# A change to a kernel

A Trainium2 kernel in Tile. Each change is traced through the code before it is run; then its result is given, and at the end why.

## The inputs

From the reference program:

~~~python
D_MODEL = 1024
BATCH = 1
SEQ = 256
DEPTH = 2
HEAD_DIM = 64
D_MIX = D_MODEL
RET_HEADS = 4
GMLP_GROUPS = 4
NSA_HEADS = 8
NSA_KV_HEADS = 2
NSA_GROUP = NSA_HEADS // NSA_KV_HEADS
RET_WIDTH = RET_HEADS * HEAD_DIM
GMLP_WIDTH = GMLP_GROUPS * HEAD_DIM
NSA_WIDTH = NSA_HEADS * HEAD_DIM
KV_WIDTH = NSA_KV_HEADS * HEAD_DIM
N_BRANCH = 3
RET_CHUNK = 128
GMLP_CHUNK = 128
CMP_LEN = 32
CMP_STRIDE = 16
CMP_HIDDEN = 128
SEL_BLOCK = 64
SEL_TOPK = 8
WINDOW = 512
NSA_Q_BLOCK = 64
ROPE_THETA = 10000.0
N_EXPERTS = 16
N_EXPERT_GROUPS = 4
EXPERTS_PER_GROUP = N_EXPERTS // N_EXPERT_GROUPS
EXPERT_TOPK = 2
D_EXPERT = 512
NORM_EPS = 1e-6
NEG_INF = -1e30
FORCE_SCORE = 1e4
IN_SPLITS = (RET_WIDTH, RET_WIDTH, RET_WIDTH, RET_WIDTH, GMLP_WIDTH, GMLP_WIDTH, NSA_WIDTH,
             KV_WIDTH, KV_WIDTH, KV_WIDTH, KV_WIDTH, KV_WIDTH, KV_WIDTH, NSA_HEADS * N_BRANCH)
N_IN = sum(IN_SPLITS)
kernel_name = "hybrid_retention_gmlp_nsa_grouped_moe"
~~~

The reference program's inputs, by name, type and shape:

~~~text
x: float32 [1, 256, 1024]
c: float32 [1, 1024]
positions: int32 [1, 256]
ada_w: float32 [2, 1024, 6144]
ada_b: float32 [2, 6144]
norm_mix_g: float32 [2, 1024]
norm_ffn_g: float32 [2, 1024]
w_in: float32 [2, 1024, 2840]
w_out: float32 [2, 1024, 1024]
ret_norm_g: float32 [2, 4, 64]
gmlp_ln_g: float32 [2, 256]
gmlp_ws: float32 [2, 4, 128, 128]
gmlp_b: float32 [2, 4, 128]
nsa_q_norm_g: float32 [2, 64]
nsa_k_norm_g: float32 [2, 3, 64]
cmp_pe_k: float32 [2, 32, 64]
cmp_pe_v: float32 [2, 32, 64]
cmp_w1_k: float32 [2, 32, 64, 128]
cmp_w2_k: float32 [2, 128, 64]
cmp_w1_v: float32 [2, 32, 64, 128]
cmp_w2_v: float32 [2, 128, 64]
router_w: float32 [1024, 16]
router_b: float32 [16]
moe_w_gate: float32 [2, 16, 1024, 512]
moe_w_up: float32 [2, 16, 1024, 512]
moe_w_down: float32 [2, 16, 512, 1024]
~~~

## The kernel

This version passes the check below. Parts that the changes do not touch are left out, as marked.

~~~python
import contextlib
import numpy as np
import concourse.bass as bass
import concourse.tile as tile
from concourse import mybir
from concourse.masks import make_identity
F32 = mybir.dt.float32
F32R = mybir.dt.float32r
BF16 = mybir.dt.bfloat16
I32 = mybir.dt.int32
AF = mybir.ActivationFunctionType
OP = mybir.AluOpType
AX = mybir.AxisListType
PSUM = bass.MemoryType.PSUM
L = 2
S = 256
NE = 16
CAP = 64
RING = 11
RES = 13
ND = 4
CAB = (((0, 2, 15), (0, 0, 16)), ((2, 4, 4), (0, 2, 8), (2, 4, 15), (0, 0, 16)))
SW = 32
NST = 4
ST0 = 4
HOT = 4
NBIG = 10
CAPS = [CAP] * HOT + [CAP + SW] + [CAP] * (NBIG - HOT - 1) + [SW] * (NE - NBIG)
XGR = (((0, 0, CAP), (1, 64, CAP), (2, 128, CAP), (3, 192, CAP)),
       ((4, 0, CAP), (5, 64, CAP), (6, 128, CAP), ("x", 192, SW)),
       ((7, 0, CAP), (8, 64, CAP), (9, 128, CAP), (10, 192, SW)),
       ((11, 0, SW), (12, 32, SW), (13, 64, SW), (14, 96, SW), (15, 128, SW)))
TB = 1
PEV = ((3,), ())
LK = 2
F1 = True
F2 = False
ENG3 = (mybir.EngineType.PE, mybir.EngineType.Activation, mybir.EngineType.DVE, mybir.EngineType.Pool)
NOVF = 8
OVE = 12
CAB0 = (0, 0)
OFL = True
WARM = (1, 6)
WV = (0, 1, 5)
NPA = ("0011", "0011")
S4P = ("00000000", "01111111")
WP = (3, 3)
TASKV = ((2, 3, 4, 5), (2, 3, 4, 5))
XRA = ((1, 1), (1, 0))
XSV = ((1, 1), (1, 0))
ADB = "D"
LAG = (0, 0, 1, 3)
FIRST = "a0 00 a1 10 a2 20 a3 a4 01 a5 11 a6 21 a7"
RETJ = (0, 1)
EPS = 1e-6
OVF = True
NEG = -1e30
GK = 2.0 * float(np.sqrt(2.0 / np.pi))
TWO_PI = 2.0 * float(np.pi)
C1 = 6.28125
C2 = 0.0019350051879882812
C3 = TWO_PI - C1 - C2
ORDER = ["s3 cmp s5 a01.0 a01.1 a01.2 a01.3 s4 a02.0 a02.1 o1 o0 a02.2 a02.3 a10.0 a10.1 a10.2 a10.3".split(),
         "s0 s1 s2 cmp s3 a11.0 a11.1 s5 a11.2 a11.3 s4 a12.0 a12.1 o1 o0 a12.2 a12.3".split()]
FILL = [["00000000", "00000000", "10101010", "10100000", "00", "21212121", "2222000000000000", 0],
        ["01010101", "01010101", "00000000", "00101010", "00", "10101010", "2222000000000000", 0, "000000000000000000000000"]]
SM = {}
_o = 0
for _n, _w in (("adab", 48), ("gmix", 8), ("gffn", 8), ("pe", 32), ("retg", 2), ("lng", 2),
               ("qkg", 4), ("w2", 128), ("cT", 8)):
    SM[_n] = (_o, _w)
    _o += _w
SMW = _o
def trunk(tc, I, out):
    nc = tc.nc
    P = 128
    V, A, G, T, Y = nc.vector, nc.scalar, nc.gpsimd, nc.tensor, nc.sync
    import contextlib
    ctx = contextlib.ExitStack()
    with ctx:
        cp = ctx.enter_context(tc.tile_pool(name="cp", bufs=1))
        ring = ctx.enter_context(tc.tile_pool(name="ring", bufs=RING))
        ps = ctx.enter_context(tc.tile_pool(name="ps", bufs=8, space=PSUM))
        up = ctx.enter_context(tc.tile_pool(name="up", bufs=1))
        NB = {"b8": 2, "c6": 2, "f4": 3, "t2": 7, "k1": 7, "wh": 5}
        def tl(cls, shape, name, dt=F32):
            return up.tile([P] + shape, dt, tag=cls, name=name, bufs=NB[cls])
        def sml(shape, name, dt=F32, bufs=1):
            return up.tile([P] + shape, dt, tag="s_" + name, name=name, bufs=bufs)
        def bank(tag="W", name="pw"):
            return ps.tile([P, 512], F32, tag=tag if ND else "b", name=name, bufs=(ND if tag == "D" else 8 - ND))
        def slot(src, name="slot"):
            n = src.shape[-1]
            t = ring.tile([P, 2048], F32, tag="slot", name=name)
            Y.dma_start(t[:, :n], src)
            return t
        def slots(src, name="slot"):
            n = src.shape[-1] // 2
            return [slot(src[:, n * i:n * i + n], name) for i in range(2)]
        sm = [cp.tile([P, SMW], F32, name=f"sm{l}") for l in range(L)]
        xT = cp.tile([P, 8, S], F32, name="xT")
        def smv(l, n):
            o, w = SM[n]
            return sm[l][:, o:o + w]
        ident = cp.tile([P, P], F32, name="ident")
        make_identity(nc, ident)
        epsc = cp.tile([P, 3], F32, name="epsc")
        G.memset(epsc[:, 0:1], EPS)
        G.memset(epsc[:, 1:2], 64.0 * EPS)
        G.memset(epsc[:, 2:3], 1.0)
        onesd = cp.tile([P, P], F32, name="onesd")
        G.memset(onesd, 1.0 / 1024)
        def sigm(out, x, scale=-1.0):
            A.activation(out, x, AF.Exp, scale=scale)
            A.activation(out, out, AF.Ln, bias=epsc[:, 2:3])
            A.activation(out, out, AF.Exp, scale=-1.0)
        def gelu(out, x, shape):
            a = tl("t2", shape, "gl")
            A.activation(a, x, AF.Square)
            V.tensor_scalar(a, a, 0.044715, 1.0, op0=OP.mult, op1=OP.add)
            V.tensor_tensor(a, a, x, op=OP.mult)
            sigm(a, a, -GK)
            V.tensor_tensor(out, a, x, op=OP.mult)
        def exp_ln_tables():
            return A.preload_act_table_set("natural_log_exp_and_others")
        exp_ln_tables()
        cb_ = tl("f4", [1024], "cb_")
        A.dma_start(cb_, I["c"].to_broadcast([P, 1024]))
        pi = tl("k1", [S], "pi", I32)
        Y.dma_start(pi, I["pos"].to_broadcast([P, S]))
        fr = cp.tile([P, 2], F32, name="fr")
        Y.dma_start(fr, I["freq"])
        Y.dma_start(xT, I["xT"])
        A.dma_start(sm[0], I["sm"][0])
        sb_ = cp.tile([P, 1024], F32, name="sb_")
        sigm(sb_, cb_)
        V.tensor_tensor(sb_, sb_, cb_, op=OP.mult)
        sT = cp.tile([P, 8], F32, name="sT")
        scol = cp.tile([P, 8, 32], F32, name="scol")
        sel2 = cp.tile([P, 2], F32, name="sel2")
        sigm(sT, smv(0, "cT"))
        V.tensor_tensor(sT, sT, smv(0, "cT"), op=OP.mult)
        V.tensor_copy(scol, sT.unsqueeze(2).to_broadcast([P, 8, 32]))
        for hf in range(2):
            V.tensor_tensor(sel2[:, hf:hf + 1], ident[:, 32 * hf:32 * hf + 1], ident[:, 64 + 32 * hf:65 + 32 * hf], op=OP.add)
        cosT = cp.tile([P, S], F32, name="cosT")
        sinT = cp.tile([P, S], F32, name="sinT")
        ang = tl("k1", [S], "ang")
        V.tensor_copy(ang, pi)
        V.tensor_scalar(ang, ang, fr[:, 0:1], None, op0=OP.mult)
        kf = tl("k1", [S], "kf")
        V.tensor_scalar(kf, ang, 1.0 / TWO_PI, 12582912.0, op0=OP.mult, op1=OP.add)
        V.tensor_scalar(kf, kf, -12582912.0, None, op0=OP.add)
        for cst in (C1, C2, C3):
            V.scalar_tensor_tensor(ang, kf, -cst, ang, op0=OP.mult, op1=OP.add)
        V.tensor_scalar(ang, ang, 3.1415925, -3.1415925, op0=OP.min, op1=OP.max)
        def angles(after):
            with tc.issue_after(after):
                A.activation(sinT, ang, AF.Sin, scale=fr[:, 1:2])
                sin_ = A.activation(cosT, ang, AF.Sin, scale=0.5)
            V.tensor_tensor(cosT, cosT, cosT, op=OP.mult)
            V.tensor_scalar(cosT, cosT, -2.0, 1.0, op0=OP.mult, op1=OP.add)
            with tc.issue_after(sin_.ins):
                return exp_ln_tables()
        mods = [cp.tile([P, 48], F32, name=f"mod{l}") for l in range(L)]
        def load_ada(l, q, s):
            return slots(I["adaw"][l, q, s], "adaslot")
        def ada_half(l, q, k, w):
            d = slice(16 * q + 2 * k, 16 * q + 2 * k + 2)
            mv_, ab_ = mods[l][:, d], smv(l, "adab")[:, d]
            for b in range(2):
                wb = w[:, 1024 * b:1024 * b + 1024]
                V.scalar_tensor_tensor(wb, wb, 1.0, sb_, op0=OP.mult, op1=OP.mult, accum_out=mv_[:, b:b + 1])
            V.tensor_tensor(mv_, mv_, ab_, op=OP.add)
        def ada_tasks(l, v, ws):
            ws = [w for p_ in ws for w in p_]
            if v not in PEV[l]:
                return [lambda k=k: ada_half(l, v // 2, 4 * (v % 2) + k, ws[k]) for k in range(4)]
            st = []
            tag = "W" if v in WV else "D"
            def step(k):
                if k == 0:
                    st.append(bank(tag, "pad"))
                for kk in range(2):
                    for hf in range(2):
                        j = 32 * (2 * kk + hf)
                        T.matmul(st[0][j:j + 32, :], scol[:, 2 * k + kk, :], ws[k][:, 1024 * kk + 512 * hf:1024 * kk + 512 * hf + 512],
                                 start=k == 0, stop=k == 3, skip_group_check=True)
                if k == 3:
                    pc = tl("t2", [512], "pc")
                    A.copy(pc, st[0])
# ... lines 192 to 194 left out
                    V.tensor_tensor(mod(l, v).rearrange("p (h i) -> p h i", h=2), pt[:, :8].rearrange("p (i h) -> p h i", h=2),
                                    smv(l, "adab")[:, 8 * v:8 * v + 8].rearrange("p (h i) -> p h i", h=2), op=OP.add)
            return [lambda k=k: step(k) for k in range(4)]
        def mod(l, v):
            return mods[l][:, v:16:2] if l == 0 and v < 2 else mods[l][:, 8 * v:8 * v + 8]
        def load_s(l, i):
            return slots(I["win4"][l] if i == 5 else I["win"][l, i], "winslot")
        def half(src, i):
            n = src.shape[-1] // 2
            return [slot(src[:, n * i:n * i + n])]
# ... lines 205 to 210 left out
        bo = cp.tile([P, 2, P], F32, name="bo")
# ... lines 212 to 215 left out
        perm = cp.tile([P, P], F32, name="perm")
# ... lines 217 to 220 left out
        kc = cp.tile([P, 16], F32, name="kc")
        capc = cp.tile([P, 16], F32, name="capc")
        identb = cp.tile([P, P], BF16, name="identb")
# ... lines 224 to 228 left out
        trib = cp.tile([P, 2, P], BF16, name="trib")
        V.tensor_copy(trib, tri)
        ub = cp.tile([P, P], BF16, name="ub")
# ... lines 232 to 234 left out
        oneb = cp.tile([P, P], BF16, name="oneb")
        G.memset(oneb, 1.0)
        zb = cp.tile([P, P], BF16, name="zb")
        G.memset(zb, 0.0)
        cm01 = cp.tile([P, 2, 16], F32, name="cm01")
# ... lines 240 to 242 left out
        cmneg = cp.tile([P, 2, 16], F32, name="cmneg")
# ... lines 244 to 246 left out
        hm = cp.tile([P, 4, 2], F32, name="hm")
# ... lines 248 to 252 left out
        iot = cp.tile([P, 2, CAP], F32, name="iot")
# ... lines 254 to 258 left out
        csel = cp.tile([P, 2, 2, 16], F32, name="csel")
# ... lines 260 to 266 left out
        kcr = cp.tile([P, 2, 16], F32, name="kcr")
        G.memset(kcr, 0.0)
        W4 = cp.tile([P, 8, 16], F32, name="W4")
        G.memset(W4, 0.0)
        cu = cp.tile([P, 2, 24], F32, name="cu")
        G.memset(cu, 0.0)
        dec = cp.tile([P, 4, 256], F32, name="dec")
        rw = cp.tile([P, 8, 16], F32, name="rw")
        rb = cp.tile([P, 16], F32, name="rb")
        sel4 = cp.tile([P, 16], F32, name="sel4")
# ... lines 277 to 279 left out
        def tables(after):
            with tc.issue_after(after):
                exp_ln_tables()
        def rms_r(l, src, last=None):
            pm = bank("W", "pm")
            for c in range(8):
                sq = tl("k1", [S], "sq")
                sq_ = A.activation(sq, src[:, c, :], AF.Square)
                T.matmul(pm[:, :S], onesd, sq, start=c == 0, stop=c == 7)
            if last is not None:
                last(sq_.ins)
            r = tl("k1", [S], "r")
            A.activation(r, pm[:, :S], AF.Ln, bias=epsc[:, 0:1])
            A.activation(r, r, AF.Exp, scale=-0.5)
            return r
        def rms(l, gname, vs, vc, src):
            gs = sml([8], "gs", bufs=2)
            V.scalar_tensor_tensor(gs, mod(l, vc), 1.0, smv(l, gname), op0=OP.add, op1=OP.mult)
            r = rms_r(l, src)
            h = tl("b8", [8, S], "h")
            for c in range(8):
                t = tl("k1", [S], "ht")
                V.scalar_tensor_tensor(t, src[:, c, :], gs[:, c:c + 1], r, op0=OP.mult, op1=OP.mult)
                A.activation(h[:, c, :], t, AF.Identity, bias=mod(l, vs)[:, c:c + 1])
            return h
        wc, fl = [0], [0]
        def whl(wv, n):
            hl = tl("wh", [2, 512], "whl", F32R)
            hi, lo = hl[:, 0, :n], hl[:, 1, :n]
            with contextlib.ExitStack() as st:
                for i_ in fence[1:]:
                    st.enter_context(tc.issue_after(i_))
                A.copy(hi, wv)
                wc[0] += 1
                (G if wc[0] % WP[fl[0]] == 0 else V).tensor_tensor(lo, wv, hi.bitcast(F32), op=OP.subtract)
            return hi, lo
        def mm3(o, a, b, start, stop):
            T.matmul(o, a[0], b[0], start=start, stop=False, skip_group_check=True)
            T.matmul(o, a[0], b[1], start=False, stop=False, skip_group_check=True)
            T.matmul(o, a[1], b[0], start=False, stop=stop, skip_group_check=True)
# ... lines 320 to 338 left out
        for l in range(L):
            yy_ = []
            with contextlib.nullcontext():
                for nm in ("yhi", "ylo"):
                    t = ring.tile([P, 8, S], F32R, tag="slot", name=nm)
                    V.tensor_copy(t[:, 0, 0:1], epsc[:, 0:1])
                    yy_.append(t)
            yhi, ylo = yy_
            ld = dict(ld0) if l == 0 else {}
# ... lines 348 to 363 left out
            def fill(n):
                for _ in range(int(n)):
                    if tasks:
                        tasks.pop(0)()
            if True:
                pp = up
# ... lines 370 to 375 left out
                def hchunk(c):
                    if l == 0:
                        ada_half(0, 0, c, a00[c])
                        V.scalar_tensor_tensor(gs[:, c:c + 1], mods[l][:, 2 * c + 1:2 * c + 2], 1.0, smv(l, "gmix")[:, c:c + 1],
                                               op0=OP.add, op1=OP.mult)
                    sh = mod(l, 0)[:, c:c + 1]
                    t = tl("k1", [S], "ht")
                    V.scalar_tensor_tensor(t, xT[:, c, :], gs[:, c:c + 1], r, op0=OP.mult, op1=OP.mult)
                    A.activation(hhi[:, c, :], t, AF.Identity, bias=sh)
                    V.scalar_tensor_tensor(hlo[:, c, :], t, sh, hhi[:, c, :].bitcast(F32), op0=OP.add, op1=OP.subtract)
# ... lines 386 to 388 left out
                def put(k0, n, src):
                    A.copy(yhi[:, k0:k0 + n, :], src)
                    V.tensor_tensor(ylo[:, k0:k0 + n, :], src, yhi[:, k0:k0 + n, :].bitcast(F32), op=OP.subtract)
                qkg = smv(l, "qkg")
                pgs = []
                for i in range(4):
                    t = sml([P], "pg", bufs=3)
                    V.tensor_scalar(t, perm, qkg[:, i:i + 1], None, op0=OP.mult)
                    pgs.append(t)
                wsT = tl("t2", [4, P], "wsT")
                bsv = sml([2, P], "bsv")
                def small_loads(after):
                    with tc.issue_after(after):
                        A.dma_start(wsT, I["ws"][l].rearrange("p (g t) -> p g t", g=4))
                        A.dma_start(bsv, I["bs"][l].rearrange("p (t n) -> p t n", t=2))
                        if l == 0:
                            A.dma_start(dec, I["decay"])
                            A.dma_start(rw, I["rw"])
                            A.dma_start(rb, I["rb"])
                            A.dma_start(sm[1], I["sm"][1])
                    G.affine_select(out=wsT, in_=wsT, compare_op=OP.is_ge,
                                    fill=0.0, base=0, pattern=[[0, 4], [1, P]], channel_multiplier=-1)
                def dz(idx, dst_fn, tag="D"):
                    pz = [bank(tag, "pz") for _ in range(2)]
                    def step(c):
                        w = whl(ld[f"s{idx}"][c // 4][:, 512 * (c % 4):512 * (c % 4) + 512], 512)
                        for t in range(4):
                            d = slice(P * t, P * t + P)
                            mm3(pz[t // 2][:, S * (t % 2):S * (t % 2) + S], (w[0][:, d], w[1][:, d]),
                                (hhi[:, c, :], hlo[:, c, :]), c == 0 and t % 2 == 0, c == 7)
                        if c == 7:
                            for t in range(2):
                                dst_fn(2 * t, pz[t].rearrange("p (u n) -> p u n", u=2))
                    return step
                def tm(idx, n, dst_fn, tag="D"):
                    pz = [bank(tag, "pz") for _ in range(2)]
                    def step(c):
                        w = whl(ld[f"s{idx}"][c // 4][:, n * (c % 4):n * (c % 4) + n], n)
                        for tt in range(2):
                            d = slice(P * tt, P * tt + P)
                            mm3(pz[tt][:, :n], (hhi[:, c, d], hlo[:, c, d]), w, c == 0, c == 7)
                        if c == 7:
                            for tt in range(2):
                                dst_fn(tt, pz[tt])
                    return step
                def run(*steps):
                    for c in range(8):
                        for step in steps:
                            step(c)
# ... lines 438 to 440 left out
                def s0(t, pz):
                    if t == 0:
                        small_loads(A.copy(zkc, pz).ins)
                    else:
                        A.copy(zk, pz)
                        A.activation(sqk, pz, AF.Square)
                qn = tl("f4", [4, S], "qn")
                def s1(t, pz):
                    zq = tl("t2", [2, S], "zq")
                    sqq = tl("t2", [2, S], "sqq")
                    A.copy(zq, pz)
                    A.activation(sqq, pz, AF.Square)
                    rope_norm(pp, zq, sqq, S, 2, qkg[:, 0:1], pgs[0], cosT, sinT, qn[:, t:t + 2, :], 1, epsc[:, 1:2])
                vt = tl("f4", [2, 512], "vt")
                def s2(tag):
                    return tm(2, 512, lambda tt, pz: A.copy(vt[:, tt, :], pz), tag)
                if l:
                    run(dz(0, s0), lambda c: fill(FILL[l][8][c]))
                else:
                    steps = [hchunk, dz(0, s0)] + [dz(1, s1)][:LK] + [s2("W")][:LK - 1]
# ... lines 461 to 468 left out
                E = tl("f4", [2, 16, 2, 16], "E")
# ... lines 470 to 519 left out
                if l or LK < 1:
                    run(dz(1, s1), lambda c: fill(FILL[l][8][8 + c]))
                if l or LK < 2:
                    run(s2("D"), lambda c: fill(FILL[l][8][16 + c]))
                rr = tl("f4", [4, S], "rr")
                def s3(t, pz):
                    zr = tl("t2", [2, S], "zr")
                    A.copy(zr, pz)
                    pr = bank("W", "prr")
                    T.matmul(pr, perm, zr, start=True, stop=True)
                    b_ = tl("t2", [2, S], "zrb")
                    cb = cosT.unsqueeze(1).to_broadcast([P, 2, S])
                    sb = sinT.unsqueeze(1).to_broadcast([P, 2, S])
                    V.tensor_tensor(b_, pr.rearrange("p (t n) -> p t n", t=2), sb, op=OP.mult)
                    V.tensor_tensor(zr, zr, cb, op=OP.mult)
                    V.tensor_tensor(rr[:, t:t + 2, :], zr, b_, op=OP.add)
                run(dz(3, s3), lambda c: fill(FILL[l][0][c]))
                bd = comp()
                gv = tl("t2", [2, 256], "gv")
                gat = sml([2, 24], "gat")
                def s5(tt, pz):
                    sigm(gat[:, tt, :], pz[:, 256:280])
                    gelu(gv[:, tt, :], pz[:, :256], [256])
                run(tm(5, 280, s5), lambda c: fill(FILL[l][1][c]))
                gatv = gat.rearrange("p t (h b) -> p t h b", b=3)
                def cmp_soft():
# ... lines 546 to 566 left out
                def cmp_turn(cs):
                    pct = bank("W", "pct")
                    for qt in range(2):
                        T.transpose(pct[:, P * qt:P * qt + P], cs[:, qt].rearrange("p h n -> p (h n)"), ident)
                    pcT = tl("k1", [S], "pcT")
                    V.tensor_copy(pcT, pct[:, :S])
                    return pcT
                def scores(j):
                    p = tl("c6", [2, 2, 384], "p")
                    for qt in range(2):
# ... lines 577 to 594 left out
                        for g in range(2):
                            for b in range(2):
                                if NPA[l][2 * g + b] == "1":
                                    A.activation(pq[:, g, b, :], pq[:, g, b, :], AF.Copy, scale=su[:, g, b:b + 1])
                                else:
                                    V.tensor_scalar(pq[:, g, b, :], pq[:, g, b, :], su[:, g, b:b + 1], None, op0=OP.mult)
                    return p
                def values(j, p):
                    pT = tl("c6", [2, 2, 384], "pT")
                    pt = bank("W", "ptp")
                    for g in range(2):
                        for b in range(2):
                            T.transpose(pt[:, (2 * g + b) * P:(2 * g + b) * P + P], p[:, g, b, :P], ident)
                    A.copy(pT[:, :, :, 0:P], pt.rearrange("p (g b n) -> p g b n", g=2, b=2))
                    for g in range(2):
                        pt = bank("W", "ptp")
# ... lines 611 to 614 left out
                        if g:
                            A.copy(pT[:, g, :, P:384], pt.rearrange("p (b n) -> p b n", b=2))
                        else:
                            V.tensor_copy(pT[:, g, :, P:384], pt.rearrange("p (b n) -> p b n", b=2))
                    po = bank("W", "po")
                    for b in range(2):
                        for kc in range(2):
                            for g in range(2):
                                T.matmul(po[64 * g:64 * g + 64, P * kc:S],
                                         vt[:, kc, 256 + 128 * b + 64 * g:256 + 128 * b + 64 * g + 64],
                                         pT[:, g, b, S * kc:S + P * kc], start=b == 0 and kc == 0, stop=False,
                                         skip_group_check=True)
                    T.matmul(po[:, :S], bd[:, j].rearrange("p h d -> p (h d)"), pcT, start=False, stop=True,
# ... lines 628 to 655 left out
                def s4(t, pz):
                    if t == 0:
                        e = tl("t2", [2, S], "sge")
                        sigm(e, pz)
                        V.tensor_tensor(e, e, pz, op=OP.mult)
                        V.tensor_tensor(yr, e, yr, op=OP.mult)
                        put(0, 2, yr)
                    else:
                        u = tl("t2", [2, S], "gu")
                        gelu(u, pz, [2, S])
                        V.tensor_tensor(yg, u, yg, op=OP.mult)
                        put(2, 2, yg)
                s4c, s4d = [0], []
                def s4_step(n=1):
                    for _ in range(int(n)):
                        if not s4d:
                            s4d.append(dz(4, s4))
                        s4d[0](s4c[0])
                        fill(FILL[l][2][s4c[0]])
                        s4c[0] += 1
                pj = {0: scores(0)}
                cs = cmp_soft()
                for j in range(4):
# ... lines 679 to 685 left out
                    s4_step(S4P[l][2 * j])
                    values(j, pj.pop(j))
                    fill(FILL[l][5][2 * j + 1])
                    s4_step(S4P[l][2 * j + 1])
# ... lines 690 to 699 left out
                for t in range(2):
# ... lines 701 to 706 left out
                    V.scalar_tensor_tensor(sg[:, t], pg[:, :S].rearrange("p (n m) -> p n m", n=2), smv(l, "lng")[:, t:t + 1],
                                           bsv[:, t, :].unsqueeze(1).to_broadcast([P, 2, P]), op0=OP.mult, op1=OP.add)
                while s4c[0] < 8:
                    s4_step()
                pw = [bank("D", f"pw{i}") for i in range(4)]
                def wsplit(k, hf):
                    return whl(ld[f"o{k // 4}"][k % 4 // 2][:, 1024 * (k % 2) + 512 * hf:1024 * (k % 2) + 512 * hf + 512], 512)
                def wmul(w, k, hf, u, stop):
                    m = 4 * hf + u
                    d = slice(P * u, P * u + P)
                    mm3(pw[m // 2][:, S * (m % 2):S * (m % 2) + S], (w[0][:, d], w[1][:, d]), (yhi[:, k, :], ylo[:, k, :]),
                        k == 4 and u % 2 == 0, stop)
                def wout(k, hf, stop):
                    w = wsplit(k, hf)
                    for u in range(4):
                        wmul(w, k, hf, u, stop)
# ... lines 723 to 729 left out
                ss = sml([2, 2], "ss")
                pts, pl = [], None
                for hf in range(2):
                    for k in (2, 3):
# ... lines 734 to 753 left out
                    for tt in range(2):
# ... lines 755 to 760 left out
                        (V.tensor_copy if XSV[hf][tt] else A.copy)(xs, pt)
                        pts.append(xs)
                    for u in range(4):
                        T.matmul(pq[32 * u:32 * u + 32, :S], rwg[:, 4 * hf + u, :], xT[:, 4 * hf + u, :], start=hf == 0, stop=hf == 1,
# ... lines 765 to 772 left out
def moe(tc, nc, l, env):
    g_ = dict(env)
    I, slots, bank, rms, mod, xT = (g_[k] for k in ("I", "slots", "bank", "rms", "mod", "xT"))
    ident, rw, rb, ub, oneb, zb, iot, W4 = (g_[k] for k in ("ident", "rw", "rb", "ub", "oneb", "zb", "iot", "W4"))
    P = 128
    V, A, G, T, Y = nc.vector, nc.scalar, nc.gpsimd, nc.tensor, nc.sync
    reuse = []
    def kept(mk):
        def f(*a, **kw):
            if not reuse:
                return mk(*a, **kw)
            key = (mk, {"paT": "ppg", "pth": "ppg", "py": "pgx"}.get(a[-1], a[-1])) if mk is bank_ else (mk, a[2] if mk is tl_ else a[1])
            if key not in reuse[0]:
                reuse[0][key] = mk(*a, **kw)
            return reuse[0][key]
        return f
    tl_, sml_, bank_ = g_["tl"], g_["sml"], bank
    tl, sml, bank = kept(tl_), kept(sml_), kept(bank_)
    mp = None
    if True:
        gs2, ss, pts, pl, epsc = (g_[k] for k in ("gs2", "ss", "pts", "pl", "epsc"))
# ... lines 794 to 804 left out
        def fence_(i_, on):
            return tc.issue_after(i_.ins) if on else contextlib.nullcontext()
        late = []
        def tokens():
            for q in range(2):
                for tt in range(2):
                    d = slice(512 * q, 512 * q + 512)
                    xs = pts[2 * q + tt]
                    A.activation(xs, xs, AF.Copy, scale=rt[:, tt:tt + 1])
                    A.copy(hi[:, tt, d], xs)
                    if XRA[q][tt]:
                        G.tensor_tensor(lo[:, tt, d], xs, hi[:, tt, d].bitcast(F32), op=OP.subtract)
                    else:
                        late.append(lambda tt=tt, d=d, xs=xs: V.tensor_tensor(lo[:, tt, d], xs, hi[:, tt, d].bitcast(F32), op=OP.subtract))
        def sm_(shape, nm, dt=F32):
            return sml(shape, nm, dt)
# ... lines 821 to 834 left out
        def wins(x, Wt, nm):
            n = x.shape[1]
            for d in range(1, 4):
                lo_, hi_ = x[:, :, 0:4 - d], x[:, :, d:4]
                V.tensor_tensor(Wt[:, :, d:d + 5 * (3 - d) + 1:5], lo_, hi_, op=OP.is_ge)
                V.tensor_tensor(Wt[:, :, 4 * d:4 * d + 5 * (3 - d) + 1:5], hi_, lo_, op=OP.is_gt)
            o_ = sm_([n, 4], nm)
            V.tensor_reduce(o_, Wt.rearrange("p n (e f) -> p n e f", e=4), axis=AX.X, op=OP.add)
            return o_
# ... lines 844 to 848 left out
        V.tensor_reduce(gsc.rearrange("p t g -> p (t g)"), st, axis=AX.X, op=OP.add)
        V.tensor_scalar(wn, wn, 1.5, None, op0=OP.is_ge)
        wg = wins(gsc, W4[:, 0:2, :], "wg")
        o1 = sm_([2, 16], "o1", BF16)
# ... lines 853 to 913 left out
        def sort():
            kc, capc, cu = g_["kc"], g_["capc"], g_["cu"]
            key = sm_([16], "nf")
            V.scalar_tensor_tensor(key, idn[:, 1, :], 16.0, kc, op0=OP.mult, op1=OP.add)
            V.tensor_scalar(idn[:, 0, :], iot[:, 0, 0:16], -1.0, None, op0=OP.add)
            cmp_ = tl("k1", [16, 16], "cmq")
            V.tensor_tensor(cmp_, key.unsqueeze(1).to_broadcast([P, 16, 16]), key.unsqueeze(2).to_broadcast([P, 16, 16]), op=OP.is_ge)
            rank = sm_([16], "gat")
            V.tensor_reduce(rank, cmp_, axis=AX.X, op=OP.add)
            nd = NE - NST
            oh = tl("k1", [nd, 16], "ohq")
            V.tensor_tensor(oh, rank.unsqueeze(1).to_broadcast([P, nd, 16]), iot[:, 0, 0:nd].unsqueeze(2).to_broadcast([P, nd, 16]),
                            op=OP.is_equal)
            rkP, gP, inP = sm_([2, 16], "rkP"), sm_([2, 16], "gP"), sm_([2, 16], "inP")
            for src, dst in ((idn, inP), (rk, rkP), (gate, gP)):
                for r in range(2):
                    tm = tl("k1", [nd, 16], "tmq")
                    V.tensor_tensor(tm, oh, src[:, r, :].unsqueeze(1).to_broadcast([P, nd, 16]), op=OP.mult)
                    V.tensor_reduce(dst[:, r, NST:], tm, axis=AX.X, op=OP.add)
                if src is idn:
                    idI = sm_([16], "idI", I32)
                    V.tensor_copy(idI[:, NST:], inP[:, 0, NST:])
                V.tensor_copy(dst[:, :, 0:NST], src[:, :, ST0:ST0 + NST])
            rkx = sm_([2], "rkx")
            V.tensor_scalar(rkx, rkP[:, :, HOT], -float(CAP), None, op0=OP.add)
            return rkP, gP, inP, idI, rkx
        def one_hot(r2, w=CAP):
            Pd = tl("k1", [2, 2 * CAP], "Pd")
            for tt in range(2):
                if w == CAP:
                    V.tensor_scalar(Pd[:, tt, :], iot.rearrange("p a s -> p (a s)"), r2[:, tt:tt + 1], None, op0=OP.is_equal)
                else:
                    V.tensor_scalar(Pd[:, tt, :].rearrange("p (q s) -> p q s", s=w), iot[:, 0:1, 0:w].to_broadcast([P, 2 * CAP // w, w]),
                                    r2[:, tt:tt + 1], None, op0=OP.is_equal)
            return Pd
        def scatter_tables(Pd, gt, e):
            pp_ = bank("W", "ppg")
            for tt in range(2):
                T.transpose(pp_[:, P * tt:P * tt + P], Pd[:, tt, :], ident)
            for tt in range(2):
                T.matmul(pp_[:, S:S + 1], Pd[:, tt, :], gt[:, tt, e:e + 1], start=tt == 0, stop=tt == 1)
            pT = tl("k1", [S], "pgT", F32R)
            V.tensor_copy(pT, pp_[:, :S])
            gc = sml([1], "gc", bufs=6)
            V.tensor_copy(gc, pp_[:, S:S + 1])
            return pT, gc
        lastu = [None]
        def up(xg, xs, w1, gu=None, cs=range(8)):
            gu = gu or bank("W", "pgu")
            for c in cs:
                for j in range(2):
                    lastu[0] = T.matmul(gu[64 * j:64 * j + 64, :], xg(c)[:, xs:xs + CAP], w1(c, j), start=c == 0, stop=c == 7,
                             skip_group_check=True).ins
            return gu
        def up_few(xg, xs, w1, gu=None, cs=range(8)):
            gu = gu or bank("W", "pgu")
            for c in cs:
                for t in range(4):
                    wv = w1(c, t // 2).rearrange("p (g k n) -> p g k n", g=2, k=2)[:, :, t % 2, :]
                    lastu[0] = T.matmul(gu[SW * t:SW * t + SW, 0:256], xg(c)[:, xs:xs + SW], wv, start=c == 0, stop=c == 7,
                             skip_group_check=True).ins
            return gu
        def act(gu, n=256):
            a = tl("k1", [n], "a")
            A.activation(a, gu[:, 0:n], AF.Silu)
            V.tensor_tensor(a, a, gu[:, n:2 * n], op=OP.mult)
            return a
        def turn(a):
            pa = bank("W", "paT")
            n = a.shape[-1]
            for ib in range(n // P):
                T.transpose(pa[:, P * ib:P * ib + P], a[:, P * ib:P * ib + P], ident)
            aT = tl("k1", [n // P, P], "aT")
            V.tensor_copy(aT, pa[:, :n].rearrange("p (b n) -> p b n", n=P))
            return aT
        def down(aT, wd, pT, gc, flat=False):
            py = bank("W", "py")
            for fc in range(4):
                j, ib = divmod(fc, 2)
                for hf in range(2):
                    T.matmul(py[64 * hf:64 * hf + 64, :], aT[:, ib, 64 * j:64 * j + 64], wd(fc)[:, 512 * hf:512 * hf + 512],
                             start=fc == 0, stop=fc == 3, skip_group_check=True)
            if flat:
                return flat_parts(py, gc, 512)
            yy = []
            for hf in range(2):
                r_ = slice(64 * hf, 64 * hf + 64)
                y = tl("f4", [512], f"yy{hf}", F32R)
                ya = A.activation(y[0:64, :], py[r_, :], AF.Copy, scale=gc[r_, :])
                V.scalar_tensor_tensor(y[64:128, :], py[r_, :], gc[r_, :], y[0:64, :].bitcast(F32), op0=OP.mult,
                                       op1=OP.subtract)
                yy.append(y)
                last[0] = ya.ins
            return yy
        def flat_parts(py, gc, n):
            yy = [tl("f4", [n], f"yy{i}", F32R) for i in range(2)]
            last[0] = A.activation(yy[0], py[:, :n], AF.Copy, scale=gc).ins
            V.scalar_tensor_tensor(yy[1], py[:, :n], gc, yy[0].bitcast(F32), op0=OP.mult, op1=OP.subtract)
            return yy
        def down_few(aT, wd, pT, gc):
            py = bank("W", "py")
            for fc in range(4):
                for q in range(4):
                    T.matmul(py[SW * q:SW * q + SW, 0:256], aT[:, 0, SW * fc:SW * fc + SW], wd(fc)[:, 256 * q:256 * q + 256],
                             start=fc == 0, stop=fc == 3, skip_group_check=True)
            return flat_parts(py, gc, 256)
        def combine(yy, pT, flat=False):
            for u in range(4) if flat else ():
                for i in range(2):
                    for hf in range(2):
                        db, r_ = 4 * hf + u, slice(64 * hf, 64 * hf + 64)
                        T.matmul(mo[db // 2][:, S * (db % 2):S * (db % 2) + S], yy[i][r_, P * u:P * u + P], pT[r_, :],
                                 start=False, stop=False, skip_group_check=True)
            if flat:
                return
            for db in range(8):
                T.matmul(mo[db // 2][:, S * (db % 2):S * (db % 2) + S], yy[db // 4][:, P * (db % 4):P * (db % 4) + P], pT,
                         start=False, stop=False, skip_group_check=True)
        def combine_few(yy, pT):
            for u in range(2):
                for i in range(2):
                    for q in range(4):
                        r_ = slice(SW * q, SW * q + SW)
                        T.matmul(mo[q][:, S * u:S * u + S], yy[i][r_, P * u:P * u + P], pT[r_, :], start=False, stop=False,
                                 skip_group_check=True)
        def extras():
            cu, capc = g_["cu"], g_["capc"]
            xr = sm_([16], "nf")
            V.scalar_tensor_tensor(xr, inP[:, 1, :], 1.0 / CAP, capc, op0=OP.mult, op1=OP.subtract)
            V.tensor_scalar(xr, xr, 0.5 - 0.5 / CAP, 8388608.0, op0=OP.add, op1=OP.add)
            V.tensor_scalar(xr, xr, -8388608.0, 0.0, op0=OP.add, op1=OP.max)
            V.tensor_copy(cu[:, 0, 8:24], xr)
            for i, d in enumerate((1, 2, 4, 8)):
                V.tensor_tensor(cu[:, 1 - i % 2, 8:24], cu[:, i % 2, 8:24], cu[:, i % 2, 8 - d:24 - d], op=OP.add)
            ce = cu[:, 0, 8:24]
            cmp_ = tl("k1", [NOVF, 16], "ocm")
            V.tensor_tensor(cmp_, ce.unsqueeze(1).to_broadcast([P, NOVF, 16]),
                            iot[:, 0, 0:NOVF].unsqueeze(2).to_broadcast([P, NOVF, 16]), op=OP.is_lt)
            eid = sm_([NOVF], "wg")
            V.tensor_reduce(eid, cmp_, axis=AX.X, op=OP.add)
            ei = sm_([NOVF + 1], "cmx", I32)
            V.tensor_copy(ei[:, NOVF:NOVF + 1], ce[:, 15:16])
            cs = sm_([16], "gat")
            V.tensor_tensor(cs, xr, ce, op=OP.subtract)
            V.tensor_tensor(cs, cs, capc, op=OP.add)
            pm_ = sm_([16], "wn")
            V.tensor_scalar(pm_, iot[:, 0, 0:16], -1.0, None, op0=OP.add)
            oh = tl("k1", [NOVF, 16], "ocm")
            V.tensor_tensor(oh, pm_.unsqueeze(1).to_broadcast([P, NOVF, 16]), eid.unsqueeze(2).to_broadcast([P, NOVF, 16]),
                            op=OP.is_equal)
            V.tensor_tensor(oh, oh, inP[:, 0, :].unsqueeze(1).to_broadcast([P, NOVF, 16]), op=OP.mult)
            ef = sm_([NOVF], "idn")
            V.tensor_reduce(ef, oh, axis=AX.X, op=OP.add)
            V.tensor_copy(ei[:, 0:NOVF], ef)
            return eid, ei, cs
        def overflow(eid, ei, cs):
            n = nc.values_load(ei[0:1, NOVF:NOVF + 1], engines=ENG3, min_val=0, max_val=NOVF)
            def weights(r):
                er = nc.values_load(ei[0:1, r:r + 1], engines=ENG3[3:], min_val=0, max_val=NE - 1)
                wt = tl("f4", [1024], "wov")
                src = I["w1"][l][bass.ds(er, 1)]
                srd = I["wd"][l][bass.ds(er, 1)].rearrange("o p n -> (o p) n")
                def w1(c, j):
                    if j == 0:
                        G.dma_start(wt, src[:, c // 4, :, 1024 * (c % 4):1024 * (c % 4) + 1024].rearrange("o p n -> (o p) n"))
                    return wt[:, 512 * j:512 * j + 512]
                at = [None]
                def wd(fc):
                    if at[0] != fc:
                        G.dma_start(wt, srd[:, 1024 * fc:1024 * fc + 1024])
                        at[0] = fc
                    return wt
                return w1, wd
            def round_(r):
                with tc.If(n > r):
                    if r == 0:
                        reuse.append({})
                    w1, wd = weights(r)
                    oh = sml([16], "st")
                    V.tensor_scalar(oh, iot[:, 0, 0:16], -1.0, eid[:, r:r + 1], op0=OP.add, op1=OP.is_equal)
                    r2 = sml([2], "r2")
                    gs_ = sml([2], "rsu")
                    sc = sml([16], "wn")
                    rks = sml([2, 16], "sel")
                    V.scalar_tensor_tensor(rks, cs.unsqueeze(1).to_broadcast([P, 2, 16]), -float(CAP), rkP, op0=OP.mult, op1=OP.add)
                    for tt in range(2):
                        V.scalar_tensor_tensor(sc, rks[:, tt, :], 1.0, oh, op0=OP.mult, op1=OP.mult, accum_out=r2[:, tt:tt + 1])
                        V.scalar_tensor_tensor(sc, gP[:, tt, :], 1.0, oh, op0=OP.mult, op1=OP.mult, accum_out=gs_[:, tt:tt + 1])
                    V.tensor_scalar(r2, r2, -float(r * CAP), None, op0=OP.add)
                    Pd = one_hot(r2)
                    Pr = tl("k1", [2, 2 * CAP], "Pr", F32R)
                    V.tensor_copy(Pr, Pd)
                    xo = gather_few(Pr)
                    gu = up(lambda c: xo[:, c, :], 0, w1)
                    pT, gc = scatter_tables(Pd, gs_.unsqueeze(2), 0)
                    combine(down(turn(act(gu)), wd, pT, gc, OFL), pT, OFL)
                    if r < NOVF - 1:
                        round_(r + 1)
                    if r == 0:
                        reuse.pop()
            round_(0)
        def group(g, rank_of):
            n = sum(w for _, _, w in XGR[g])
            Pm = tl("t2", [2, n], "Pm", F32R)
            runs = []
            for p, o, w in XGR[g]:
                if runs and w == runs[-1][2] and p == runs[-1][0] + runs[-1][3]:
                    runs[-1][3] += 1
                else:
                    runs.append([p, o, w, 1])
            for tt in range(2):
                for p, o, w, k in runs:
                    V.tensor_tensor(Pm[:, tt, o:o + w * k].rearrange("p (e s) -> p e s", e=k), iot[:, 0:1, 0:w].to_broadcast([P, k, w]),
                                    rank_of(tt, p, k).unsqueeze(2).to_broadcast([P, k, w]), op=OP.is_equal)
            xg = []
            while late:
                late.pop(0)()
            def piece(c0, u):
                if u == 0:
                    xg.append(tl("t2", [2, n], "xg"))
                return xg[c0 // 2], u
            gather(Pm, n, piece)
            return lambda c: xg[c // 2][:, c % 2, :]
        def rank_of(tt, p, k):
            if p == "x":
                return rkx[:, tt:tt + 1]
            return rkP[:, tt, p:p + k]
        last = [None, None, None]
        xgs = group(0, lambda tt, p, k: rk[:, tt, ST0 + p:ST0 + p + k])
        rkP, gP, inP, idI, rkx = sort()
        pend = None
        for g4, members in enumerate(XGR):
            order = sorted(members, key=lambda m: HOT + 0.5 if m[0] == "x" else m[0])
            for k, (p, xo_, w) in enumerate(order):
                e = HOT if p == "x" else p
                few = w == SW
                if p != "x":
                    if e < NST:
                        s1, sd = [I["w1"][l, ST0 + e, i] for i in range(2)], I["wd"][l, ST0 + e]
                    else:
                        er = nc.values_load(idI[0:1, e:e + 1], engines=(mybir.EngineType.SP,), min_val=0, max_val=NE - 1)
                        s1 = I["w1"][l][bass.ds(er, 1)]
                        s1 = [s1[:, i].rearrange("o p n -> (o p) n") for i in range(2)]
                        sd = I["wd"][l][bass.ds(er, 1)].rearrange("o p n -> (o p) n")
                    wa = [t.rearrange("p (c j n) -> p c j n", c=2, j=2) for i in range(2) for t in slots(s1[i], "w1slot")]
                    wb = []
                    for i in range(2):
                        wb.append(tl("wh", [1024], "wd_"))
                        Y.dma_start(wb[i], sd[:, 1024 * i:1024 * i + 1024])
                    w2_ = tl("c6", [2, 1024], "wd2")
                    Y.dma_start(w2_, sd[:, 2048:4096].rearrange("p (f n) -> p f n", f=2))
                    wb += [w2_[:, 0], w2_[:, 1]]
                w1 = lambda c, j, wa=wa: wa[c // 2][:, c % 2, j, :]
                wd = lambda fc, wb=wb: wb[fc]
                up_ = up_few if few else up
                CA, CB = next(x[:2] for x in CAB[l] if e < x[2]) if k else CAB0
                def tables_():
                    if p == "x":
                        return scatter_tables(one_hot(rkx, w), gP, HOT)
                    if e < NST:
                        return scatter_tables(one_hot(rk[:, :, ST0 + e], w), gate, ST0 + e)
                    return scatter_tables(one_hot(rkP[:, :, e], w), gP, e)
                gu = up_(xgs, xo_, w1, None, range(CA)) if CA else None
                if pend:
                    aT = turn(pend[0])
                gu = up_(xgs, xo_, w1, gu, range(CA, CB))
                if pend:
                    (combine_few if pend[4] else combine)((down_few if pend[4] else down)(aT, *pend[1:4]), pend[2])
                pT, gc = tables_()
                gu = up_(xgs, xo_, w1, gu, range(CB, 8))
                pend = (act(gu, 128 if few else 256), wd, pT, gc, few)
                if p != "x":
                    with fence_(rk_, F2):
                        g_["fill"](FILL[l][6][e])
                if e == 0:
                    ovf = extras()
                if k == len(order) - 1 and g4 < 3:
                    xgs = group(g4 + 1, rank_of)
                if e == OVE:
                    overflow(*ovf)
                if e == RES:
                    last[2] = lastu[0]
        combine_few(down_few(turn(pend[0]), *pend[1:4]), pend[2])
        for m in (0, 2, 4, 6, 1, 3, 5, 7):
            b, u = m // 2, m % 2
            last[1] = V.scalar_tensor_tensor(xT[:, m, :], mo[b][:, S * u:S * u + S], mod(l, 5)[:, m:m + 1], xT[:, m, :],
                                   op0=OP.mult, op1=OP.add).ins
        return [last[2]] + last[:2]
def pack(inp):
    f = {k: np.asarray(v) for k, v in inp.items()}
    L = 2
    C = np.ascontiguousarray
    o = {}
    o["xT"] = C(f["x"][0].T.reshape(8, 128, 256).transpose(1, 0, 2))
    o["c"] = C(f["c"].reshape(1, 1024))
    o["pos"] = C(f["positions"].reshape(1, 256))
    fr = np.power(np.float32(10000.0), -np.arange(32, dtype=np.float32) / np.float32(32)).astype(np.float32)
    sg = np.concatenate([-np.ones(32, np.float32), np.ones(32, np.float32)])
    o["freq"] = C(np.stack([np.tile(fr, 4), np.tile(sg, 2)], 1))
    lg = np.log1p(-np.power(2.0, -5.0 - np.arange(4)))
    m = np.arange(128)[:, None]
    n = np.arange(256)[None]
    dec = np.stack([np.where(n >= m, np.exp((n - m) * g), 0.0) for g in lg], 1)
    o["decay"] = C((dec / 8).astype(np.float32))
    blk = [8 * v + i for i in range(8) for v in range(2)] + list(range(16, 48))
    aw = f["ada_w"].transpose(0, 2, 1).reshape(L, 48, 128, 1024)
    aw = np.stack([aw[0, blk], aw[1]])
    aw = C(aw.reshape(L, 3, 4, 4, 128, 1024).transpose(0, 1, 2, 4, 3, 5)).reshape(L, 6, 2, 128, 4096)
    nat = f["ada_w"].reshape(L, 2, 4, 128, 6, 1024).transpose(0, 4, 1, 3, 2, 5).reshape(L, 6, 2, 128, 4096)
    for l in range(L):
        for v in PEV[l]:
            aw[l, v] = nat[l, v]
    o["adaw"] = aw.reshape(L, 3, 4, 128, 4096)
    w = f["w_in"].reshape(L, 8, 128, 2840)
    cols = lambda a, b: list(range(a, b))
    q = []
    for j in range(4):
        q += cols(1536 + 64 * j, 1600 + 64 * j) + cols(1536 + 64 * (4 + j), 1600 + 64 * (4 + j))
    order = [cols(2048, 2304) + cols(2304, 2432) + cols(2560, 2688), q,
             cols(512, 768) + cols(2432, 2560) + cols(2688, 2816), cols(0, 512), cols(768, 1280)]
    o["win"] = C(np.stack([w[..., i].transpose(0, 2, 1, 3) for i in order], 1)).reshape(L, 5, 128, 4096)
    o["win4"] = C(w[..., cols(1280, 1536) + cols(2816, 2840)].transpose(0, 2, 1, 3)).reshape(L, 128, 2240)
    rows = cols(0, 512)
    for j in range(4):
        rows += cols(512 + 64 * j, 576 + 64 * j) + cols(512 + 64 * (4 + j), 576 + 64 * (4 + j))
    o["wout"] = C(f["w_out"][:, rows].reshape(L, 2, 4, 128, 1024).transpose(0, 1, 3, 2, 4)).reshape(L, 2, 128, 4096)
    w1 = np.stack([f["cmp_w1_k"], f["cmp_w1_v"]], 1).reshape(L, 2, 16, 128, 128)
    o["cmpw"] = C(w1.transpose(0, 3, 1, 2, 4)).reshape(L, 128, 4096)
    pe = np.stack([f["cmp_pe_k"], f["cmp_pe_v"]], 1).reshape(L, 2, 16, 128).transpose(0, 3, 1, 2).reshape(L, 128, 32)
    t2 = lambda a: a.reshape(L, 2, 128).transpose(0, 2, 1)
    qk = np.concatenate([f["nsa_q_norm_g"][:, None], f["nsa_k_norm_g"]], 1)
    qk = np.concatenate([qk, qk], 2).transpose(0, 2, 1)
    w2 = np.stack([f["cmp_w2_k"], f["cmp_w2_v"]], 2).reshape(L, 128, 128)
    bs = np.repeat(f["gmlp_b"].reshape(L, 2, 2, 1, 128), 64, 3).reshape(L, 2, 128, 128).transpose(0, 2, 1, 3).reshape(L, 128, 256)
    ws = f["gmlp_ws"].transpose(0, 3, 1, 2).reshape(L, 128, 512)
    col = lambda a: a.reshape(L, -1, 128).transpose(0, 2, 1)
    o["sm"] = C(np.concatenate([np.stack([col(f["ada_b"])[0][:, blk], col(f["ada_b"])[1]]), col(f["norm_mix_g"]), col(f["norm_ffn_g"]), pe,
                                t2(f["ret_norm_g"]), t2(f["gmlp_ln_g"]), qk, w2,
                                np.repeat(f["c"].reshape(1, 8, 128).transpose(0, 2, 1), L, 0)], 2))
    o["bs"] = C(bs)
    o["ws"] = C(ws)
    o["rw"] = C(f["router_w"].reshape(8, 128, 16).transpose(1, 0, 2))
    o["rb"] = C(np.repeat(f["router_b"][None], 128, 0))
    gu = np.stack([f["moe_w_gate"].reshape(L, 16, 8, 128, 2, 256), f["moe_w_up"].reshape(L, 16, 8, 128, 2, 256)], 5)
    o["w1"] = C(gu.reshape(L, 16, 2, 4, 128, 2, 2, 256).transpose(0, 1, 2, 4, 3, 5, 6, 7)).reshape(L, 16, 2, 128, 4096)
    o["wd"] = C(f["moe_w_down"].reshape(L, 16, 4, 128, 1024).transpose(0, 1, 3, 2, 4)).reshape(L, 16, 128, 4096)
    return o
def kernel(**inputs):
    import concourse.bacc as bacc
    from concourse.bass_utils import run_bass_kernel_spmd
    arrays = {f"{n}_dram": a for n, a in pack(inputs).items()}
    nc = bacc.Bacc("TRN2", target_bir_lowering=False, num_devices=1)
    I = {n[:-5]: nc.dram_tensor(n, a.shape, mybir.dt.from_np(a.dtype), kind="ExternalInput").ap() for n, a in arrays.items()}
    out = nc.dram_tensor("out_dram", (128, 8, S), F32, kind="ExternalOutput").ap()
    with tile.TileContext(nc) as tc:
        trunk(tc, I, out)
    r = run_bass_kernel_spmd(nc, [arrays], core_ids=[0])
    o = r.results[0]["out_dram"]
    return np.ascontiguousarray(o.transpose(2, 1, 0)).reshape(1, S, 1024)
~~~

## The check

Each version is built for the chip and then run in the instruction-level simulator with its race detector on. The run must end, and the outputs must be finite and agree with the reference within bounds. A version can fail by a data race, a semaphore race, a deadlock, NaN or inf, wrong values, a read of memory that it has not written, or a refusal by the build. The simulator fills memory that was never written with NaN and refuses most reads of bytes that still belong to an earlier tile. Tile gives a tile its slot at its first write; tiles of one tag take their slots in the order in which the code first writes them, while other ready work may be reordered; a deadlock over slots is found when the kernel is built.

## Change 1, to the kernel above

~~~diff
--- before.py
+++ after.py
@@ -19,7 +19,7 @@
 RING = 11
 RES = 13
 ND = 4
-CAB = (((0, 2, 15), (0, 0, 16)), ((2, 4, 4), (0, 2, 8), (2, 4, 15), (0, 0, 16)))
+LEAD = 2
 SW = 32
 NST = 4
 ST0 = 4
@@ -30,7 +30,6 @@
        ((4, 0, CAP), (5, 64, CAP), (6, 128, CAP), ("x", 192, SW)),
        ((7, 0, CAP), (8, 64, CAP), (9, 128, CAP), (10, 192, SW)),
        ((11, 0, SW), (12, 32, SW), (13, 64, SW), (14, 96, SW), (15, 128, SW)))
-TB = 1
 PEV = ((3,), ())
 LK = 2
 F1 = True
@@ -38,7 +37,6 @@
 ENG3 = (mybir.EngineType.PE, mybir.EngineType.Activation, mybir.EngineType.DVE, mybir.EngineType.Pool)
 NOVF = 8
 OVE = 12
-CAB0 = (0, 0)
 OFL = True
 WARM = (1, 6)
 WV = (0, 1, 5)
@@ -1141,7 +1139,7 @@
         last = [None, None, None]
         xgs = group(0, lambda tt, p, k: rk[:, tt, ST0 + p:ST0 + p + k])
         rkP, gP, inP, idI, rkx = sort()
-        pend = None
+        pend, done = None, []
         for g4, members in enumerate(XGR):
             order = sorted(members, key=lambda m: HOT + 0.5 if m[0] == "x" else m[0])
             for k, (p, xo_, w) in enumerate(order):
@@ -1166,21 +1164,23 @@
                 w1 = lambda c, j, wa=wa: wa[c // 2][:, c % 2, j, :]
                 wd = lambda fc, wb=wb: wb[fc]
                 up_ = up_few if few else up
-                CA, CB = next(x[:2] for x in CAB[l] if e < x[2]) if k else CAB0
                 def tables_():
                     if p == "x":
                         return scatter_tables(one_hot(rkx, w), gP, HOT)
                     if e < NST:
                         return scatter_tables(one_hot(rk[:, :, ST0 + e], w), gate, ST0 + e)
                     return scatter_tables(one_hot(rkP[:, :, e], w), gP, e)
+                CA = LEAD if k else 0
                 gu = up_(xgs, xo_, w1, None, range(CA)) if CA else None
+                if done:
+                    done.pop(0)()
                 if pend:
                     aT = turn(pend[0])
-                gu = up_(xgs, xo_, w1, gu, range(CA, CB))
+                pT, gc = tables_()
                 if pend:
-                    (combine_few if pend[4] else combine)((down_few if pend[4] else down)(aT, *pend[1:4]), pend[2])
-                pT, gc = tables_()
-                gu = up_(xgs, xo_, w1, gu, range(CB, 8))
+                    yy = (down_few if pend[4] else down)(aT, *pend[1:4])
+                    done.append(lambda yy=yy, t=pend[2], few_=pend[4]: (combine_few if few_ else combine)(yy, t))
+                gu = up_(xgs, xo_, w1, gu, range(CA, 8))
                 pend = (act(gu, 128 if few else 256), wd, pT, gc, few)
                 if p != "x":
                     with fence_(rk_, F2):
@@ -1190,9 +1190,12 @@
                 if k == len(order) - 1 and g4 < 3:
                     xgs = group(g4 + 1, rank_of)
                 if e == OVE:
+                    while done:
+                        done.pop(0)()
                     overflow(*ovf)
                 if e == RES:
                     last[2] = lastu[0]
+        done.pop(0)()
         combine_few(down_few(turn(pend[0]), *pend[1:4]), pend[2])
         for m in (0, 2, 4, 6, 1, 3, 5, 7):
             b, u = m // 2, m % 2
~~~

### Trace

1. Hunks in order.
 - Constants: `CAB` is replaced by `LEAD = 2`; `TB` and `CAB0` are deleted.
 - `pend, done = None, []`: a Python list of deferred combines.
 - Loop body: the lead is `CA = LEAD if k else 0`. A deferred combine runs after the lead. `tables_()` moves ahead of `down`. The combine goes into a lambda, and the rest of `up_` is one range. Touched are tag W banks (gu, paT, ppg, py), the accumulators `mo`, and tags k1 (Pd, pgT, aT, a), f4 (yy0, yy1) and gc.
 - `if e == OVE`: `done` is drained before `overflow`.
 - After the loop: one `done.pop(0)()` ahead of the last down and combine.

2. Deleted names. `CAB` and `CAB0` were read only by the removed `CA, CB = ...` line among the printed lines, and `CB` has no reader left. `TB` has no printed reader. Omitted lines cannot be judged.

3. First trips by hand.
 - Group 0, k=0, e=0: CA=0, so gu is None. `done` is empty and `pend` is None, so the turn is skipped. `tables_()` runs, then `up_(..., None, range(0, 8))` takes a bank and starts it at c=0. `pend` holds expert 0.
 - e=1: CA=2 and gu gets c=0,1. `done` is empty. turn(a0), tables(1), down(0), append combine(0), c=2..7, act.
 - e=2: gu lead, then combine(0), turn(a1), tables(2), down(1), append combine(1).
 So `done` never holds more than one entry at the pop.

4. Does the lambda capture the right values? `yy=yy, t=pend[2], few_=pend[4]` are default arguments, evaluated before `pend = (act(...), ...)` rebinds. `yy` is rebound only on the next trip. e=10 is the first few expert of group 2. Its combine is created in e=11 with `few_` True, while that of 9 is created in e=10 with False. "x" has w == SW, so few, and its closure is made in e=5. The right function goes with each.

5. Could accumulation in gu be cut? c runs 0,1 and then 2..7 into one bank, with `start=c == 0` on the first only. The matmuls between target pa, pp, py and `mo`, which are other banks. By the Trainium skill's PSUM page, `first_mm` clears only the bank and quadrants written. Within c=0 the two j halves, or the four 32-partition outputs of `up_few`, lie in different quadrants. Nothing clears gu part-way.

6. W banks: 8-ND = 4. For k>0 the first writes run gu, pa, pp, py. `turn` drains pa through `aT`; pp is drained by the `pT` and `gc` copies; py is drained by the yy writes. None of these drains needs a later W tile. The next gu takes whichever bank is free; the earlier gu is drained by `act`, before it in code. For k=0 the order is pa, pp, py, gu. A deferred combine holds no W bank, so the gather between groups finds none held by `pend` or `done`.

7. f4 has 3 slots, and this is where deferral could lock. down(i-1) writes yy0 and yy1, which stay live until combine(i-1) on the next trip. At e=2 the pop of combine(0) precedes down(1) in code, so yy(0) is releasable before yy(1) needs a second slot. Peak live is two, with one slot to spare. On every trip with `pend` the pop comes first.

8. Now f4 inside `overflow`. Under `reuse`, the names wov, yy0 and yy1 are each created once and kept through nested rounds: all 3 slots. A pending combine there would hold two and lock. At e=12 `done` holds combine(11); `while done: done.pop(0)()` comes before `overflow(*ovf)`, so f4 is emptied in code order first. The list is then empty, and `if done:` at e=13 skips.

9. k1 has 7 slots. Within a trip the live tiles are at most pT(i-2), until its combine, then pT(i-1), a(i-1), aT, Pd, pT(i), and a(i) once a(i-1) has been read by the turn. Peak is below 7. In `overflow` the kept k1 tiles are Pd, Pr, pgT, a, aT, five, plus pend's pT(12) and a(12), seven. pT(11) would be an eighth, but the drain releases it. In `extras` at e=0 `done` is empty; cmp_ and oh join pT(0) and a(0). If the unseen gather takes k1 or f4 tiles, its need is unknown; at that point `done` and `pend` hold three k1 and two f4 tiles. The printed `piece` writes its output into t2.

10. Weights. Does a deferral hold them longer? `down` still runs on the next trip; only the combine is deferred, and it reads yy and pT alone. wh holds wb(i-1) and wb(i), four of 5; c6 holds two of 2. On the "x" trip no new load occurs and wb(4) serves both 4 and x. In trip 5 down(x) reads it while wb(5) fills the other slots, again four and two. w1 slots: 4 per expert out of 11, released by ups that come before later needs.

11. xg lifetime. All of `up_(..., range(CA, 8))` of the last member precedes `group(g4 + 1, ...)` in code, and k=0 uses no lead. No combine reads xg.

12. Tables moved before down: `one_hot` reads rk, rkP or rkx, and `scatter_tables` reads gate or gP. All are written in `sort` or earlier. `extras` reuses tags nf, wg, cmx, gat and wn, but runs after tables(0) and touches neither rk nor gP. gc has 6 slots, with only two live at a time. `_few` matmuls read gc nowhere; it is read in `flat_parts` within `down_few`.

13. Could different row tiles collide in one `mo` bank? `combine_few` sends row group q to `mo[q]` only, one row tile per bank. Full-K `combine` uses all rows. The flat combine in the overflow is unchanged and lies inside the `If`. The drained combine_few(11) precedes it, with the routing, gather, ups, turn and down of the round between. By the PSUM page the error is for different row tiles of one tiling mode; `combine_few` reads 32 rows and the flat combine 64, which are different modes.

14. Tail. At e=13 combine(12) is appended, at 14 it is popped and 13 appended, at 15 13 is popped and 14 appended. After the loop the pop runs combine(14), then down and combine of 15. Each of the 17 contributions (0..15 and x) is added exactly once, before the readers `V.scalar_tensor_tensor(xT...)`. `last[0]` is the final yy activation and `last[2]` is the up of e=13, as its index requires; neither names a missing instruction.

15. Forecast. No fault follows from the printed lines. The riskiest new access is yy and pT held across to the next trip and up to the overflow. It is closed by `if done: done.pop(0)()` before `down` and by the `while done` drain before `overflow`. What remains open is only slot demand in omitted gather and fill lines. The version is expected to pass.

Verdict before the run: it passes the check (chance of passing: 88 in 100).

### Result

The version passed the check.

## Why change 1 passed

A near version deadlocked:

~~~text
DeadlockException: Deadlock detected!
Tile pg_5033 (needed by I-5034, InstTensorScalarPtr from kernel.py::394) is waiting for a slot of tag 's_pg' of pool 'up' (bufs=3); all of that tag's slots are held by pg_5027, pg_5029, pg_5031.
Tile Pd_3627 (needed by I-3603, BassTileConditionalBlock from kernel.py::1086) is waiting for a slot of tag 'k1' of pool 'up' (bufs=7); only 3 of that tag's slots are held (by a_3587, pgT_3416, pgT_3538), but this control-flow block can't start until as many are free as its body uses.
[cut]
~~~

From that version to this one:

~~~diff
--- before.py
+++ after.py
@@ -1191,4 +1191,6 @@
                     xgs = group(g4 + 1, rank_of)
                 if e == OVE:
+                    while done:
+                        done.pop(0)()
                     overflow(*ovf)
                 if e == RES:
~~~

The change keeps each combine one trip longer, so its `pT` and two `yy` tiles stay live. The place most likely to break is `overflow(*ovf)` at `e == OVE`. There `tc.If` is scheduled as a unit, and under `reuse` its body keeps five printed k1 tiles: `Pd`, `Pr`, `pgT`, `a`, `aT`. After trip 12, `pend` holds `a` and `pT` of expert 12. An undrained `done` adds the `pT` of expert 11.

The near version lacked `while done: done.pop(0)()`. Its message says only three k1 slots are held, by `a_3587`, `pgT_3416` and `pgT_3538`. These are likely expert 12's `a`, expert 11's `pT` and expert 12's `pT`. The block cannot start until enough slots are free: 7 - 3 = 4, and it needs 5. The combine that would free the third comes later in code, behind the block.

The drain puts that combine first, so two are held and five are free. It also empties f4, where `wov`, `yy0` and `yy1` need all 3 slots; the message, which is cut, names no f4 wait. The `s_pg` wait is likely a knock-on in later code. The block-start rule comes from the message; the count of five comes from the code.

The trace in hindsight. The forecast was right. Step 9 decided it: five kept k1 tiles plus expert 12's two make seven, and "pT(11) would be an eighth, but the drain releases it". The near run's three held tiles match. Step 8 names the same drain for f4: three kept plus two pending against 3 slots. That is sound from the code but is not named in the printed message. Step 9's doubt about the gather between groups, and step 15's about omitted gather and fill lines, rested on left-out lines; the passing build settles the slot demand. Step 13's use of different tiling modes between row tiles is not settled for the chip by this pass; not run there.

To carry over. When a change defers work past a Tile `If` block, add all other tiles still live across the block, tag by tag, to every slot the whole block body uses, and where the sum exceeds the tag's slots, check that a release stands before the block in code.
